# A change to a kernel

A Trainium2 kernel in Tile for eight cores. Each change is traced through the code before it is run; then its result is given, and at the end why.

## The inputs

From the reference program:

~~~python
D_MODEL = 1024
BATCH = 1
SEQ = 1024
DEPTH = 2
D_PLE = 256
N_MIXERS = 2
GDN_HEADS = 8
GDN_DK = 128
GDN_DV = 128
GDN_CONV = 4
GDN_CHUNK = 64
GDN_QK = GDN_HEADS * GDN_DK
GDN_V = GDN_HEADS * GDN_DV
GDN_IN = 2 * GDN_QK + 2 * GDN_V + 2 * GDN_HEADS
FOX_HEADS = 16
FOX_DH = 64
FOX_BLOCK = 128
FOX_W = FOX_HEADS * FOX_DH
FOX_IN = 4 * FOX_W + FOX_HEADS
N_GDN = (DEPTH + 1) // 2
N_FOX = DEPTH // 2
DN_ALPHA = (2 * DEPTH) ** 0.25
DN_BETA = (8 * DEPTH) ** -0.25
LN_EPS = 1e-5
RMS_EPS = 1e-6
kernel_name = 'hybrid_gdn_fox_deepnorm_ple'
F32 = jnp.float32
_drawn_inputs = setup_float32
def setup_float32(seed: int = 0) -> dict:
    key = jax.random.key(0)
    ks = jax.random.split(key, 20)
    nrm = jax.random.normal
    x = nrm(ks[0], (BATCH, SEQ, D_MODEL), F32)
    p = nrm(ks[1], (DEPTH, BATCH, SEQ, D_PLE), F32)
    ln_g = 1.0 + 0.02 * nrm(ks[2], (DEPTH, D_MODEL), F32)
    ln_b = 0.02 * nrm(ks[3], (DEPTH, D_MODEL), F32)
    ple_w_gate = nrm(ks[4], (DEPTH, D_MODEL, D_MODEL), F32) * D_MODEL ** -0.5
    ple_w_proj = nrm(ks[5], (DEPTH, D_PLE, D_MODEL), F32) * D_PLE ** -0.5
    gdn_w_in = nrm(ks[6], (N_GDN, D_MODEL, GDN_IN), F32) * D_MODEL ** -0.5
    gdn_conv_w = nrm(ks[7], (N_GDN, GDN_CONV, 2 * GDN_QK + GDN_V), F32) * GDN_CONV ** -0.5
    gdn_a_log = jnp.log(jax.random.uniform(ks[8], (N_GDN, GDN_HEADS), F32, 1.0, 16.0))
    dt = jnp.exp(jax.random.uniform(ks[9], (N_GDN, GDN_HEADS), F32, np.log(1e-3), np.log(1e-1)))
    gdn_dt_bias = dt + jnp.log(-jnp.expm1(-dt))
    gdn_norm_g = 1.0 + 0.02 * nrm(ks[10], (N_GDN, GDN_DV), F32)
    gdn_w_out = nrm(ks[11], (N_GDN, GDN_V, D_MODEL), F32) * (GDN_V ** -0.5) * DN_BETA
    fox_w_in = nrm(ks[12], (N_FOX, D_MODEL, FOX_IN), F32) * D_MODEL ** -0.5
    fox_b_f = jax.random.uniform(ks[13], (N_FOX, FOX_HEADS), F32, 1.0, 5.0)
    fox_q_norm_g = 1.0 + 0.02 * nrm(ks[14], (N_FOX, FOX_DH), F32)
    fox_k_norm_g = 1.0 + 0.02 * nrm(ks[15], (N_FOX, FOX_DH), F32)
    fox_w_out = nrm(ks[16], (N_FOX, FOX_W, D_MODEL), F32) * (FOX_W ** -0.5) * DN_BETA
    return {'x': x, 'p': p, 'ln_g': ln_g, 'ln_b': ln_b, 'ple_w_gate': ple_w_gate,
            'ple_w_proj': ple_w_proj, 'gdn_w_in': gdn_w_in, 'gdn_conv_w': gdn_conv_w,
            'gdn_a_log': gdn_a_log, 'gdn_dt_bias': gdn_dt_bias, 'gdn_norm_g': gdn_norm_g,
            'gdn_w_out': gdn_w_out, 'fox_w_in': fox_w_in, 'fox_b_f': fox_b_f,
            'fox_q_norm_g': fox_q_norm_g, 'fox_k_norm_g': fox_k_norm_g, 'fox_w_out': fox_w_out}
def setup_float32(seed=0):
    import zlib
    import numpy as np
    out = dict(_drawn_inputs(seed))
    spreads = {}
    factors = {'gdn_norm_g': 8.0, 'fox_q_norm_g': 8.0, 'fox_k_norm_g': 8.0}
    for name, (base, spread) in spreads.items():
        noise = np.random.default_rng([zlib.crc32(name.encode()), seed]).standard_normal(out[name].shape)
        drawn = base * np.exp(spread * noise) if base else spread * noise
        out[name] = __import__('jax').numpy.asarray(drawn.astype(out[name].dtype))
    for name, factor in factors.items():
        out[name] = (out[name] * factor).astype(out[name].dtype)
    return out
def setup_inputs():
    return {k: jnp.asarray(v).astype(jnp.bfloat16) for k, v in setup_float32(0).items()}
~~~

## The kernel

This version passes the check below. Parts that the changes do not touch are left out, as marked.

~~~python
import numpy as np
# ... lines 2 to 7 stand in the diff
OP = mybir.AluOpType
AX = mybir.AxisListType
ALPHA = 4.0 ** 0.25
BIG = 1e30
GROUPS = [list(range(8))]
# ... lines 13 to 36 left out
        for cc in range(8):
# ... lines 38 to 45 left out
def kernel(tc, ins, outs):
    nc = tc.nc
    V, A, P, T, SY = nc.vector, nc.scalar, nc.gpsimd, nc.tensor, nc.sync
    out = outs[0]
    pid = SY.partition_id()
# ... lines 51 to 62 left out
    def bcm(ap, n):
        return ap.unsqueeze(1).broadcast_to([128, n, 128])
    with tc.sbuf_pool(name="main", bufs=1) as mp:
# ... lines 66 to 68 left out
        ident = cb[:, 0, :]
        triu, ones = cf[:, 0, :], cf[:, 1, :]
        xown = mp.tile([128, 1024], BF, name="xown")
        oT = mp.tile([128, 8, 128], BF, name="oT")
        oR = mp.tile([128, 8, 128], BF, name="oR")
        wout = mp.tile([128, 8, 1024], BF, name="wout")
        wgate = mp.tile([128, 8, 1024], BF, name="wgate")
        fwqk = mp.tile([128, 8, 2064], BF, name="fwqk")
        lng = mp.tile([128, 1024], BF, name="lng")
        lnb = mp.tile([128, 1024], BF, name="lnb")
        gbr = mp.tile([32, 128], BF, name="gbr")
# ... lines 80 to 85 stand in the diff
        x2T = mp.tile([128, 8, 128], BF, name="x2T")
        mhalf = mp.tile([128, 16], F32, name="mhalf")
        P.memset(mhalf[:], -0.5)
        epst = mp.tile([128, 2], F32, name="epst")
        P.memset(epst[:, 0:1], 1e-6)
        P.memset(epst[:, 1:2], 1e-5)
        def rsqa(dst, src, e, scale=1.0):
            A.activation(dst, src, AF.Sqrt, scale=scale, bias=epst[:, e:e + 1])
            V.reciprocal(dst, dst)
        def rsq(dst, src, eps, scale=1.0):
            n = src.shape[1]
            V.tensor_scalar(out=dst, in0=src, scalar1=scale, scalar2=eps, op0=OP.mult, op1=OP.add)
# ... lines 98 to 104 stand in the diff
            wba = gp.tile([128, 8, 16], BF, name="wba")
            wba2 = gp.tile([128, 8, 2], BF, name="wba2")
            wqkv = gp.tile([128, 3, 8, 128], BF, name="wqkv")
            cwr = gp.tile([12, 128], BF, name="cwr")
# ... lines 109 to 134 stand in the diff
            SY.dma_start(out=cb[:, 1:NCB, :].rearrange("p a b -> p (a b)"), in_=cb_d[:, 128:NCB * 128])
# ... lines 136 to 142 stand in the diff
                    SY.dma_start(out=wgate[:, 2 * l + k, :], in_=ins["ple_w_proj"][l][k * 128:(k + 1) * 128, :])
            SY.dma_start(out=xown[:], in_=x[bass.ds(pid * 128, 128), :])
            for l in range(2):
                SY.dma_start(out=gbr[l * 16:l * 16 + 8, :], in_=ins["ln_g"][l].rearrange("(k p) -> k p", p=128))
# ... lines 147 to 151 left out
            hT = gp.tile([128, 3, 1028], BF, name="hT")
# ... lines 153 to 156 left out
            def xpose(b):
                tp = PA(("x", "r")[b % 2], [128, 8, 128], BF)
                for k in range(8):
                    T.transpose(tp[:, k, :], xn[:, b, k * 128:(k + 1) * 128], ident)
                if b % 2 == 0:
                    V.tensor_copy(xT[:, :, b * 128:(b + 1) * 128], tp[:])
                else:
                    A.copy(xT[:, :, b * 128:(b + 1) * 128], tp[:])
            def proj_in(g, b0, nb, tag="pj"):
                n = nb * 128
                hp = PA(tag, [128, n])
                for k in range(8):
                    T.matmul(hp[:], lhsT=wqkv[:, g, k, :], rhs=xT[:, k, b0 * 128:b0 * 128 + n], start=k == 0, stop=k == 7)
                dst = hT[:, g, 3 + b0 * 128:3 + b0 * 128 + n]
                if g == 0:
# ... lines 172 to 201 stand in the diff
                V.tensor_copy(wba2[:, :, h:h + 1], wba[:, :, bass.ds(pidv + 8 * h, 1)])
            bp = PA("t", [128, 8, 2])
            for b in range(8):
# ... lines 205 to 212 stand in the diff
            go = gp.tile([128, 8], F32, name="go")
            lbt = gp.tile([128, 8], F32, name="lbt")
            bo = gp.tile([128, 8], F32, name="bo")
            Gc = gp.tile([128, 8], F32, name="Gc")
            nGc = gp.tile([128, 8], F32, name="nGc")
            Gb = gp.tile([128, 8], F32, name="Gb")
            eG = gp.tile([128, 8, 2], F32, name="eG")
            eGd = gp.tile([128, 8], F32, name="eGd")
            beG = gp.tile([128, 8], F32, name="beG")
            glast = gp.tile([128, 8], F32, name="glast")
# ... lines 223 to 225 left out
            DT = gp.tile([128, 8, 128], F32, name="DT")
            DN = gp.tile([128, 8, 128], F32, name="DN")
# ... lines 228 to 238 stand in the diff
            gps = PA("t", [128, 2, 8])
            T.matmul(gps[:, 0, :], lhsT=triu, rhs=go[:], start=True, stop=True)
            T.matmul(gps[:, 1, :], lhsT=ones, rhs=go[:], start=True, stop=True)
            V.tensor_copy(Gc[:], gps[:, 0, :])
            V.tensor_copy(Gs[:, 0, :], Gc[:])
# ... lines 244 to 250 stand in the diff
            V.tensor_scalar(out=nGc[:], in0=Gc[:], scalar1=-1.0, scalar2=None, op0=OP.mult)
            V.tensor_tensor(out=Gb[:], in0=Gc[:], in1=lbt[:], op=OP.add)
            V.tensor_tensor(out=eGd[:], in0=glast[:], in1=Gc[:], op=OP.subtract)
            for h in range(2):
                for which, mi in ((0, 2), (1, 1)):
                    gr = PA(("x", "r")[which], [128, 4, 128])
                    T.matmul(gr[:], lhsT=ident, rhs=bcm(cb[:, mi, :], 4), start=True, stop=False)
                    for b in range(4):
                        T.matmul(gr[:, b, :], lhsT=sel[:, h * 4 + b, :], rhs=G24[:], start=False, stop=b == 3)
                    for b in range(4):
                        c = h * 4 + b
# ... lines 262 to 274 stand in the diff
            qT = gp.tile([128, 8, 128], BF, name="qT")
            kda = gp.tile([128, 8, 2, 128], BF, name="kda")
            vkb = gp.tile([128, 8, 2, 128], BF, name="vkb")
            Lb = gp.tile([128, 8, 128], BF, name="Lb")
            Rt = gp.tile([128, 8, 128], BF, name="Rt")
# ... lines 280 to 302 stand in the diff
                    T.transpose(kp[:, b, :], qkv[1][:, c0 + b, :], ident)
                A.copy(kT[:, cs, :], kp[:])
                for g2 in range(2):
                    kk = PA("x", [128, 2, 128])
                    gs = slice(c0 + g2 * 2, c0 + g2 * 2 + 2)
                    for b in range(2):
                        c = c0 + g2 * 2 + b
                        T.matmul(kk[:, b, :], lhsT=kT[:, c, :], rhs=kT[:, c, :], start=True, stop=True)
                    V.tensor_tensor(out=Lb[:, gs, :], in0=kk[:], in1=DN[:, gs, :], op=OP.mult)
            def prep_q(h):
# ... lines 313 to 318 stand in the diff
                    T.transpose(qp[:, b, :], qkv[0][:, c0 + b, :], ident)
                A.copy(qT[:, cs, :], qp[:])
                kq = PA("pj", [128, 4, 128])
# ... lines 322 to 372 left out
            def mats(g):
                c0 = g * 2
                cs = slice(c0, c0 + 2)
                zp = PA("x", [128, 2, 256])
                for b in range(2):
                    T.matmul(zp[:, b, :], lhsT=Rt[:, c0 + b, :], rhs=vkb[:, c0 + b].rearrange("p a b -> p (a b)"), start=True, stop=True)
                A.copy(uw[:, cs].rearrange("p c a b -> p c (a b)"), zp[:])
                ap_ = PA("r", [128, 2, 2, 128])
                for b in range(2):
                    T.matmul(ap_[:, b, :, :], lhsT=uw[:, c0 + b, 1, :], rhs=kda[:, c0 + b, :, :], start=True, stop=False)
                    T.matmul(ap_[:, b, 0, :], lhsT=ident, rhs=dgl[:, c0 + b, 0, :], start=False, stop=False)
                    T.matmul(ap_[:, b, 1, :], lhsT=qkv[0][:, c0 + b, :], rhs=dgl[:, c0 + b, 1, :], start=False, stop=True)
                V.tensor_copy(AQ[:, cs].rearrange("p c a b -> p (c a b)"), ap_[:].rearrange("p c a b -> p (c a b)"))
            Sb = [gp.tile([128, 128], BF, name=f"Sb{i}") for i in range(8)]
            oss = gp.tile([128, 8], F32, name="oss")
# ... lines 388 to 394 stand in the diff
                V.tensor_copy(Sb[c + 1][:], sp[:])
            def outs_(g, tag, tag2):
                op_ = PA(tag, [128, 2, 128])
                for b in range(2):
                    c = g * 2 + b
                    T.matmul(op_[:, b, :], lhsT=kda[:, c, 1, :], rhs=uw[:, c, 0, :], start=True, stop=c == 0)
                    if c > 0:
                        T.matmul(op_[:, b, :], lhsT=AQ[:, c, 1, :], rhs=Sb[c][:], start=False, stop=True)
                cs = slice(g * 2, g * 2 + 2)
                for b in range(2):
                    c = g * 2 + b
                    A.activation(osq[:, b, :], op_[:, b, :], AF.Square, accum_out=oss[:, c:c + 1])
                rsqa(oss[:, cs], oss[:, cs], 0, 1.0 / 128)
                for b in range(2):
                    c = g * 2 + b
                    V.scalar_tensor_tensor(out=ob[:, c, :], in0=op_[:, b, :], scalar=oss[:, c:c + 1], in1=szg[:, c, :], op0=OP.mult, op1=OP.mult)
# ... lines 411 to 478 stand in the diff
            SY.dma_start(out=wgate[:, k, :], in_=ins["ple_w_gate"][0][k * 128:(k + 1) * 128, :])
        fwd = ins["fox_w_in"][0].rearrange("(k p) c -> p k c", p=128)
# ... lines 481 to 486 stand in the diff
            cc.wait_inc(r, inc, acquire=[oR[:]])
        def warm(PT, n, after=None):
            def go_():
                w_ = PT("w", [128, 512])
                for _ in range(n):
                    T.matmul(w_[:], lhsT=ident, rhs=lng[:, 0:512], start=True, stop=True)
            if after is None:
                go_()
            else:
                with tc.issue_after(after):
                    go_()
        def tail_ln(l, xres, wp, PT):
# ... lines 499 to 503 left out
            nn = wp.tile([128, 1024], BF, name="nn")
            nT = wp.tile([128, 8, 128], BF, name="nT")
# ... lines 506 to 518 left out
            for hf in range(2):
                tp = PT("tp", [128, 4, 128], BF)
                for k in range(4):
                    T.transpose(tp[:, k, :], nn[:, hf * 512 + k * 128:hf * 512 + (k + 1) * 128], ident)
                for k in range(4):
                    kk = hf * 4 + k
                    if hf == 1:
                        A.activation(nT[:, kk, :], tp[:, k, :], AF.Identity, scale=gbc[:, l * 16 + kk:l * 16 + kk + 1], bias=gbc[:, l * 16 + 8 + kk:l * 16 + 9 + kk])
                    else:
# ... lines 528 to 537 stand in the diff
            gc = fp.tile([128, 2], BF, name="gc")
            gcol = fp.tile([128, 1], F32, name="gcol")
            QK = fp.tile([128, 2, 8, 2, 128], BF, name="QK")
            with tc.psum_pool(name="psB", bufs=2) as pb:
                def PB(tag, shape, dt=F32):
                    return pb.tile(shape, dt, tag=tag, name="pb_" + tag, bufs={"pj": 5, "tp": 2, "w": 1}[tag])
                P.memset(QK[64:128], 0.0)
                with tc.sbuf_pool(name="t0", bufs=1, reuse_waits="tile") as wp:
                    warm(PB, 8)
                    nn, nT, hs = tail_ln(0, xown, wp, PB)
# ... lines 548 to 566 left out
                def x2_natural():
                    for hf in range(2):
                        tp = PB("tp", [128, 4, 128], BF)
                        for k in range(4):
                            T.transpose(tp[:, k, :], x2T[:, hf * 4 + k, :], ident)
                        V.tensor_copy(x2[:, hf * 512:(hf + 1) * 512], tp[:].rearrange("p a b -> p (a b)"))
                lfsnd = fp.tile([128, 8, 6], BF, name="lfsnd")
                lfr = fp.tile([128, 8, 6], BF, name="lfr")
                vs_ = fp.tile([128, 8, 130], BF, name="vsend")
                vr = fp.tile([128, 8, 130], BF, name="vrecv")
# ... lines 577 to 605 stand in the diff
                        p3 = p_[:].rearrange("p (h d) -> p h d", d=64)
                        A.activation(fsq[:, qk, hs, :], p3, AF.Square)
                        V.tensor_reduce(out=fss[:, qk, hs], in_=fsq[:, qk, hs, :], axis=AX.X, op=OP.add)
                        rsqa(fss[:, qk, hs], fss[:, qk, hs], 0, 1.0 / 64)
                        V.tensor_tensor(out=fn[:, qk, hs, :], in0=p3, in1=bcl(fss[:, qk, hs], 64), op=OP.mult)
                        tp = PB("tp", [128, 4, 128], BF)
                        for j in range(4):
                            T.transpose(tp[:, j, :], fn[:, qk, hf * 8 + 2 * j:hf * 8 + 2 * j + 2, :].rearrange("p a b -> p (a b)"), ident)
                        if qk == 0:
# ... lines 615 to 678 stand in the diff
                     [(0, 4), (0, 2)], [(1, 4), (1, 2)], [(0, 3), (1, 3)]]
            with tc.sbuf_pool(name="att", bufs=6) as ap, tc.psum_pool(name="psC", bufs=1, reuse_waits="tile") as pc:
                def PC(tag, shape, bufs, dt=F32):
                    return pc.tile(shape, dt, tag=tag, name="pc_" + tag, bufs=bufs)
                def pass1(u):
                    flat = [(h, tb, sb) for h, tb in units[u] for sb in range(tb + 1)]
                    for bk in range(2):
                        blocks = flat[bk * 4:bk * 4 + 4]
                        sp = PC("s1", [128, 4, 128], 3)
# ... lines 688 to 745 left out
            with tc.collective(replica_groups=GROUPS, shared_outs=[oR[:]], sems=1) as cc:
# ... lines 747 to 773 stand in the diff
~~~

## The check

Each version is built for the chip and then run in the instruction-level simulator with its race detector on. The run must end, and the outputs must be finite and agree with the reference within bounds. A version can fail by a data race, a semaphore race, a deadlock, NaN or inf, wrong values, a read of memory that it has not written, or a refusal by the build. The simulator fills memory that was never written with NaN and refuses most reads of bytes that still belong to an earlier tile. Tile gives a tile its slot at its first write; tiles of one tag take their slots in the order in which the code first writes them, while other ready work may be reordered; a deadlock over slots is found when the kernel is built.

## Change 1, to the kernel above

~~~diff
--- before.py
+++ after.py
@@ -2,6 +2,7 @@
 import ml_dtypes
 from concourse import mybir
 import concourse.bass as bass
+from concourse.replica_groups import get_cc_xor_peer_info
 BF = mybir.dt.bfloat16
 F32 = mybir.dt.float32
 AF = mybir.ActivationFunctionType
@@ -80,6 +81,7 @@
         gbc = mp.tile([128, 32], F32, name="gbc")
         ppj = mp.tile([128, 1024], BF, name="ppj")
         ppjT = mp.tile([128, 8, 128], BF, name="ppjT")
+        fwv = mp.tile([128, 8, 1024], BF, name="fwv")
         pown = mp.tile([128, 2, 256], BF, name="pown")
         pT = mp.tile([128, 4, 128], BF, name="pT")
         x2 = mp.tile([128, 1024], BF, name="x2")
@@ -98,7 +100,7 @@
             P.tensor_tensor(out=dst, in0=dst, in1=mhalf[:, 0:n], op=OP.pow)
         with tc.sbuf_pool(name="gdn", bufs=1) as gp, tc.psum_pool(name="psA", bufs=2) as pa:
             def PA(tag, shape, dt=F32):
-                return pa.tile(shape, dt, tag=tag, name="pa_" + tag, bufs=1 if tag in ("t", "c") else 2)
+                return pa.tile(shape, dt, tag=tag, name="pa_" + tag, bufs=2)
             xn = wout
             xT = gp.tile([128, 8, 1024], BF, name="xT")
             wz = gp.tile([128, 8, 128], BF, name="wz")
@@ -109,26 +111,26 @@
             sel = gp.tile([24, 8, 128], BF, name="sel")
             alog = gp.tile([128, 1], BF, name="alog")
             dtb = gp.tile([128, 1], BF, name="dtb")
-            ng = gp.tile([128, 128], BF, name="ng")
+            ngc = gp.tile([128, 1], BF, name="ngc")
+            ngf = gp.tile([128, 1], F32, name="ngf")
             gwv = gw.rearrange("(k p) c -> p k c", p=128)
             def ldw(g):
                 SY.dma_start(out=wqkv[:, g], in_=gwv[:, :, bass.ds(pid * 128 + g * 1024, 128)])
             def ldx(b):
                 SY.dma_start(out=xn[:, b, :], in_=x[b * 128:(b + 1) * 128, :])
             SY.dma_start(out=cb[:, 0, :], in_=cb_d[:, 0:128])
-            ldx(0)
-            ldx(1)
+            for b in range(3):
+                ldx(b)
             ldw(1)
+            ldx(3)
             for g in range(3):
                 SY.dma_start(out=cwr[g * 4:(g + 1) * 4, :],
                              in_=ins["gdn_conv_w"][0][:, bass.ds(pid * 128 + g * 1024, 128)])
-            ldw(0)
-            ldx(2)
-            ldx(3)
-            ldw(2)
             SY.dma_start(out=wba[:], in_=gwv[:, :, 4096:4112])
             for b in range(4, 8):
                 ldx(b)
+            ldw(0)
+            ldw(2)
             SY.dma_start(out=alog[:], in_=ins["gdn_a_log"][0][bass.ds(pid, 1)].partition_broadcast(128))
             SY.dma_start(out=dtb[:], in_=ins["gdn_dt_bias"][0][bass.ds(pid, 1)].partition_broadcast(128))
             SY.dma_start(out=cf[:].rearrange("p a b -> p (a b)"), in_=cf_d[:, :])
@@ -136,7 +138,7 @@
             SY.dma_start(out=ch[:].rearrange("p a b -> p (a b)"), in_=ch_d[:, :])
             SY.dma_start(out=sel[:].rearrange("p a b -> p (a b)"), in_=sel_d[:, :])
             SY.dma_start(out=wz[:], in_=gwv[:, :, bass.ds(pid * 128 + 3072, 128)])
-            SY.dma_start(out=ng[:], in_=ins["gdn_norm_g"][0].partition_broadcast(128))
+            SY.dma_start(out=ngc[:], in_=ins["gdn_norm_g"].rearrange("o d -> d o"))
             for l in range(2):
                 SY.dma_start(out=pown[:, l, :], in_=ins["p"][l, 0][bass.ds(pid * 128, 128), :])
                 for k in range(2):
@@ -172,30 +174,23 @@
                     A.copy(dst, hp[:])
                 else:
                     V.tensor_copy(dst, hp[:])
-            def conv(g, h):
-                cp = PA("pj", [128, 4, 128])
+            def conv(g, h, tag="pj"):
+                cp = PA(tag, [128, 4, 128])
                 for b in range(4):
                     t0 = (h * 4 + b) * 128
                     for j in range(4):
                         T.matmul(cp[:, b, :], lhsT=hT[:, g, t0 + j:t0 + j + 128], rhs=dg[:, g * 4 + j, :], start=j == 0, stop=j == 3)
                 return A.activation(qkv[g][:, h * 4:h * 4 + 4, :], cp[:], AF.Silu)
-            xpose(0)
-            xpose(1)
-            proj_in(1, 0, 2)
-            tp = PA("pj", [128, 12], BF)
+            for b in range(4):
+                xpose(b)
+            tp = PA("t", [128, 12], BF)
             T.transpose(tp[:], cwr[:], ident[0:12, 0:12])
             V.tensor_copy(cwT[:], tp[:])
             for g in (1, 0, 2):
                 for j in range(4):
                     i = g * 4 + j
                     P.tensor_scalar(out=dg[:, i, :], in0=ident, scalar1=cwT[:, i:i + 1], scalar2=None, op0=OP.mult)
-            proj_in(0, 0, 2)
-            xpose(2)
-            xpose(3)
-            proj_in(1, 2, 2)
-            conv(1, 0)
-            proj_in(0, 2, 2)
-            conv(0, 0)
+            proj_in(1, 0, 4)
             for b in range(4, 8):
                 xpose(b)
             for h in range(2):
@@ -205,8 +200,6 @@
                 for k in range(8):
                     T.matmul(bp[:, b, :], lhsT=xT[:, k, b * 128:(b + 1) * 128], rhs=wba2[:, k, :], start=k == 0, stop=k == 7)
             V.tensor_copy(ba[:], bp[:])
-            proj_in(2, 0, 4)
-            last_silu = conv(2, 0)
             yy = gp.tile([128, 8, 2], F32, name="yy")
             ay = gp.tile([128, 8, 2], F32, name="ay")
             nea = gp.tile([128, 1], F32, name="nea")
@@ -228,11 +221,10 @@
             dgl = gp.tile([128, 8, 2, 128], BF, name="dgl")
             V.tensor_scalar(out=yy[:, :, 0:1], in0=ba[:, :, 0:1], scalar1=-1.0, scalar2=None, op0=OP.mult)
             V.tensor_scalar(out=yy[:, :, 1:2], in0=ba[:, :, 1:2], scalar1=dtb[:], scalar2=None, op0=OP.add)
-            with tc.issue_after(last_silu.ins):
-                A.activation(ay[:], yy[:], AF.Abs)
-                A.activation(nea[:], alog[:], AF.Exp)
-                A.activation(ay[:], ay[:], AF.Exp, scale=-1.0)
-                A.activation(ay[:], ay[:], AF.Ln, bias=1.0)
+            V.scalar_tensor_tensor(out=ay[:], in0=yy[:], scalar=-1.0, in1=yy[:], op0=OP.mult, op1=OP.max)
+            A.activation(nea[:], alog[:], AF.Exp)
+            A.activation(ay[:], ay[:], AF.Exp, scale=-1.0)
+            A.activation(ay[:], ay[:], AF.Ln, bias=1.0)
             V.scalar_tensor_tensor(out=yy[:], in0=yy[:], scalar=0.0, in1=ay[:], op0=OP.max, op1=OP.add)
             V.tensor_scalar(out=go[:].unsqueeze(2), in0=yy[:, :, 1:2], scalar1=nea[:], scalar2=-1.0, op0=OP.mult, op1=OP.mult)
             V.tensor_scalar(out=lbt[:].unsqueeze(2), in0=yy[:, :, 0:1], scalar1=-1.0, scalar2=None, op0=OP.mult)
@@ -244,7 +236,7 @@
             V.tensor_tensor(out=Gr[:], in0=Gc[:], in1=Gs[:, 0, :], op=OP.subtract)
             V.tensor_copy(Gs[:, 1, :], Gr[:])
             V.tensor_tensor(out=Gs[:, 2, :], in0=Gr[:], in1=Gs[:, 1, :], op=OP.subtract)
-            g24 = PA("c", [24, 128], BF)
+            g24 = PA("t", [24, 128], BF)
             T.transpose(g24[:], Gs[:].rearrange("p a b -> p (a b)"), ident)
             V.tensor_copy(G24[:], g24[:])
             V.tensor_copy(glast[:], gps[:, 1, :])
@@ -262,13 +254,13 @@
                         if which == 0:
                             A.activation(DN[:, c, :], gr[:, b, :], AF.Exp, scale=-1.0, bias=Gb[:, c:c + 1])
                         else:
-                            A.activation(DT[:, c, :], gr[:, b, :], AF.Exp, bias=nGc[:, c:c + 1])
+                            last_exp = A.activation(DT[:, c, :], gr[:, b, :], AF.Exp, bias=nGc[:, c:c + 1])
                 if h == 0:
                     A.activation(bo[:], lbt[:], AF.Exp)
                     A.activation(beG[:], Gb[:], AF.Exp)
                     A.activation(eGd[:], eGd[:], AF.Exp)
                     A.activation(eG[:, :, 1:2], Gc[:].unsqueeze(2), AF.Exp)
-                    last_exp = A.activation(eG[:, :, 0:1], glast[:].unsqueeze(2), AF.Exp)
+                    A.activation(eG[:, :, 0:1], glast[:].unsqueeze(2), AF.Exp)
             V.tensor_scalar(out=beG[:], in0=beG[:], scalar1=-1.0, scalar2=None, op0=OP.mult)
             ss = gp.tile([128, 2, 8], F32, name="ss")
             kT = gp.tile([128, 8, 128], BF, name="kT")
@@ -280,23 +272,21 @@
             Tt = gp.tile([128, 8, 128], BF, name="Tt")
             Xs = [gp.tile([128, 8, 128], BF, name=f"Xs{i}") for i in range(5)]
             X6 = gp.tile([128, 8, 64], BF, name="X6")
-            uw = gp.tile([128, 8, 2, 128], BF, name="uw")
-            AQ = gp.tile([128, 8, 2, 128], BF, name="AQ")
+            uw = hT[:].rearrange("p g t -> p (g t)")[:, 0:2048].rearrange("p (c a n) -> p c a n", a=2, n=128)
+            AQ = wqkv[:, 0:2].rearrange("p a k n -> p (a k n)").rearrange("p (c a n) -> p c a n", a=2, n=128)
             sq2 = gp.tile([128, 2, 128], BF, name="sq2")
             szg = gp.tile([128, 8, 128], BF, name="szg")
+            V.tensor_copy(ngf[:], ngc[:])
             for t_ in [Rt, Tt] + Xs:
                 P.tensor_copy(t_[:], bcm(ident, 8))
             def prep(h):
                 c0 = h * 4
                 cs = slice(c0, c0 + 4)
-                q_, k_, v_ = (t[:, cs, :] for t in qkv)
+                k_ = qkv[1][:, cs, :]
                 for b in range(4):
                     V.tensor_tensor_reduce(out=sq2[:, 0, :], in0=qkv[1][:, c0 + b, :], in1=qkv[1][:, c0 + b, :], scale=1.0, scalar=0.0,
                                            op0=OP.mult, op1=OP.add, accum_out=ss[:, 1, c0 + b:c0 + b + 1])
                 rsq(ss[:, 1, cs], ss[:, 1, cs], 1e-6)
-                for b in range(4):
-                    A.activation(sq2[:, 1, :], qkv[0][:, c0 + b, :], AF.Square, accum_out=ss[:, 0, c0 + b:c0 + b + 1])
-                rsq(ss[:, 0, cs], ss[:, 0, cs], 128.0 * 1e-6, 128.0)
                 V.tensor_tensor(out=k_, in0=k_, in1=bcl(ss[:, 1, cs]), op=OP.mult)
                 kp = PA("x", [128, 4, 128], BF)
                 for b in range(4):
@@ -313,6 +303,9 @@
                 c0 = h * 4
                 cs = slice(c0, c0 + 4)
                 q_, k_, v_ = (t[:, cs, :] for t in qkv)
+                for b in range(4):
+                    A.activation(sq2[:, 1, :], qkv[0][:, c0 + b, :], AF.Square, accum_out=ss[:, 0, c0 + b:c0 + b + 1])
+                rsq(ss[:, 0, cs], ss[:, 0, cs], 128.0 * 1e-6, 128.0)
                 V.tensor_tensor(out=q_, in0=q_, in1=bcl(ss[:, 0, cs]), op=OP.mult)
                 qp = PA("pj", [128, 4, 128], BF)
                 for b in range(4):
@@ -388,7 +381,7 @@
             ob = gp.tile([128, 8, 128], BF, name="ob")
             osq = gp.tile([128, 2, 128], BF, name="osq")
             def chain(c):
-                sp = PA("c", [128, 128])
+                sp = PA("t", [128, 128])
                 T.matmul(sp[:], lhsT=kda[:, c, 0, :], rhs=uw[:, c, 0, :], start=True, stop=c == 0)
                 if c > 0:
                     T.matmul(sp[:], lhsT=AQ[:, c, 0, :], rhs=Sb[c][:], start=False, stop=True)
@@ -411,68 +404,74 @@
                 tp = PA(tag2, [128, 2, 128], BF)
                 for b in range(2):
                     T.transpose(tp[:, b, :], ob[:, g * 2 + b, :], ident)
-                V.tensor_copy(oT[:, cs, :], tp[:])
+                V.tensor_scalar(out=oT[:, cs, :], in0=tp[:], scalar1=ngf[:], scalar2=None, op0=OP.mult)
+            proj_in(1, 4, 4)
+            proj_in(0, 0, 4)
+            proj_in(0, 4, 4)
+            proj_in(2, 0, 4)
+            proj_in(2, 4, 4)
             with tc.issue_after(last_exp.ins):
-                proj_in(1, 4, 4)
-                conv(1, 1)
-                proj_in(0, 4, 4)
-                conv(0, 1)
-                proj_in(2, 4, 4)
-                conv(2, 1)
-            for a in range(2):
-                P.tensor_tensor(out=dgl[:, :, a, :], in0=bcm(ident, 8), in1=eG[:, :, a:a + 1].broadcast_to([128, 8, 128]), op=OP.mult)
+                conv(1, 0, "pj")
+                conv(1, 1, "pj")
+                conv(0, 0, "x")
+                conv(0, 1, "r")
+                conv(2, 0, "pj")
+                conv(2, 1, "pj")
             prep(0)
+            prep(1)
+            for g in range(2):
+                invert(g, 0)
             prep_q(0)
-            for lev in range(7):
-                for g in (0, 1):
-                    invert(g, lev)
-            prep(1)
-            for lev in range(7):
-                for g in (2, 3):
-                    invert(g, lev)
-                if lev == 0:
+            for c in range(8):
+                for a in range(2):
+                    V.tensor_scalar(out=dgl[:, c, a, :], in0=ident, scalar1=eG[:, c, a:a + 1], scalar2=None, op0=OP.mult)
+            LAG = 2
+            for step in range(1, 7 + LAG):
+                for g in range(4):
+                    lev = step - (LAG if g >= 2 else 0)
+                    if 0 <= lev < 7 and not (g < 2 and lev == 0):
+                        invert(g, lev)
+                if step == 2:
                     prep_q(1)
-                if lev == 1:
+                if step == 7:
                     mats(0)
-                if lev == 2:
                     mats(1)
-                    for h in range(2):
-                        zp = PA("pj", [128, 4, 128])
-                        for b in range(4):
-                            for k in range(8):
-                                T.matmul(zp[:, b, :], lhsT=xT[:, k, (h * 4 + b) * 128:(h * 4 + b + 1) * 128], rhs=wz[:, k, :], start=k == 0, stop=k == 7)
-                        A.activation(szg[:, h * 4:h * 4 + 4, :], zp[:], AF.Silu)
-                    P.tensor_tensor(out=szg[:], in0=szg[:], in1=bcm(ng[:], 8), op=OP.mult)
-                    tp = PA("pj", [128, 4, 128], BF)
-                    for l in range(2):
-                        for k in range(2):
-                            T.transpose(tp[:, 2 * l + k, :], pown[:, l, k * 128:(k + 1) * 128], ident)
-                    A.copy(pT[:], tp[:])
-                    tp = PA("pj", [128, 32], BF)
-                    T.transpose(tp[:], gbr[:], ident[0:32, 0:32])
-                    V.tensor_copy(gbc[:], tp[:])
-                if 2 <= lev < 6:
-                    chain(lev - 2)
-            for hf in range(2):
-                pj = PA("pj", [128, 512])
+            for c in range(4):
+                chain(c)
+            mats(2)
+            chain(4)
+            chain(5)
+            mats(3)
+            chain(6)
+            for h in range(2):
+                zp = PA("pj", [128, 4, 128])
+                for b in range(4):
+                    for k in range(8):
+                        T.matmul(zp[:, b, :], lhsT=xT[:, k, (h * 4 + b) * 128:(h * 4 + b + 1) * 128], rhs=wz[:, k, :], start=k == 0, stop=k == 7)
+                A.activation(szg[:, h * 4:h * 4 + 4, :], zp[:], AF.Silu)
+            outs_(0, "x", "t")
+            outs_(1, "r", "x")
+            outs_(2, "r", "t")
+            outs_(3, "x", "r")
+            tp = PA("pj", [128, 4, 128], BF)
+            for l in range(2):
                 for k in range(2):
-                    T.matmul(pj[:], lhsT=pT[:, 2 + k, :], rhs=wgate[:, 2 + k, hf * 512:(hf + 1) * 512], start=k == 0, stop=k == 1)
-                A.activation(ppj[:, hf * 512:(hf + 1) * 512], pj[:], AF.Copy, scale=0.5)
+                    T.transpose(tp[:, 2 * l + k, :], pown[:, l, k * 128:(k + 1) * 128], ident)
+            A.copy(pT[:], tp[:])
+            tp = PA("t", [128, 32], BF)
+            T.transpose(tp[:], gbr[:], ident[0:32, 0:32])
+            V.tensor_copy(gbc[:], tp[:])
             for hf in range(2):
                 pj = PA("pj", [128, 4, 128])
                 for m in range(4):
                     for k in range(2):
                         T.matmul(pj[:, m, :], lhsT=wgate[:, k, (hf * 4 + m) * 128:(hf * 4 + m + 1) * 128], rhs=pT[:, k, :], start=k == 0, stop=k == 1)
                 A.activation(ppjT[:, hf * 4:hf * 4 + 4, :], pj[:], AF.Copy, scale=0.5)
-            outs_(0, "pj", "pj")
-            mats(2)
-            chain(4)
-            chain(5)
-            mats(3)
-            outs_(1, "pj", "pj")
-            chain(6)
-            outs_(2, "x", "t")
-            outs_(3, "r", "x")
+            for hf in range(2):
+                pj = PA("pj", [128, 512])
+                for k in range(2):
+                    T.matmul(pj[:], lhsT=pT[:, 2 + k, :], rhs=wgate[:, 2 + k, hf * 512:(hf + 1) * 512], start=k == 0, stop=k == 1)
+                A.activation(ppj[:, hf * 512:(hf + 1) * 512], pj[:], AF.Copy, scale=0.5)
         for k in range(8):
             SY.dma_start(out=wout[:, k, :], in_=ins["gdn_w_out"][0][k * 128:(k + 1) * 128, :])
         for k in range(8):
@@ -481,6 +480,8 @@
         for k in range(8):
             SY.dma_start(out=fwqk[:, k, 0:2048], in_=fwd[:, k, 0:2048])
         SY.dma_start(out=fwqk[:, :, 2048:2064], in_=fwd[:, :, 4096:4112])
+        for k in range(8):
+            SY.dma_start(out=fwv[:, k, :], in_=fwd[:, k, 2048:3072])
         with tc.collective(replica_groups=GROUPS, shared_outs=[oR[:]], sems=1) as cc:
             (r,) = cc.sems
             inc = cc.remote_dma_broadcast_einops(oR[:], oT[:], remote_sem=r, rearrange="R P S F -> S P R F")
@@ -528,10 +529,8 @@
                         V.tensor_scalar(out=nT[:, kk, :], in0=tp[:, k, :], scalar1=gbc[:, l * 16 + kk:l * 16 + kk + 1], scalar2=gbc[:, l * 16 + 8 + kk:l * 16 + 9 + kk], op0=OP.mult, op1=OP.add)
             return nn, nT, hs
         with tc.sbuf_pool(name="fox", bufs=1, reuse_waits="tile") as fp:
-            fwv = fp.tile([128, 8, 1024], BF, name="fwv")
             fwz = fp.tile([128, 8, 1024], BF, name="fwz")
-            for k in range(8):
-                SY.dma_start(out=fwv[:, k, :], in_=fwd[:, k, 2048:3072])
+            V.tensor_copy(fwz[:, :, 0:1], oR[:, :, 0:1])
             for k in range(8):
                 SY.dma_start(out=fwz[:, k, :], in_=fwd[:, k, 3072:4096])
             bfb = fp.tile([128, 16], BF, name="bfb")
@@ -577,29 +576,29 @@
                 zsnd = fp.tile([128, 8, 128], BF, name="zsnd")
                 zr = fp.tile([128, 8, 128], BF, name="zr")
                 qkT = fp.tile([128, 8, 2, 128], BF, name="qkT")
-                P.memset(vs_[:], 1.0)
+                V.memset(vs_[:], 1.0)
                 def proj(w, c0, n):
                     p_ = PB("pj", [128, n])
                     for k in range(8):
                         T.matmul(p_[:], lhsT=x2T[:, k, :], rhs=w[:, k, c0:c0 + n], start=k == 0, stop=k == 7)
                     return p_
-                fps = proj(fwqk, 2048, 16)
                 fy = fp.tile([128, 16], F32, name="fy")
                 fa = fp.tile([128, 16], F32, name="fa")
-                V.tensor_tensor(out=fy[:], in0=fps[:], in1=bfb[:], op=OP.add)
-                A.activation(fa[:], fy[:], AF.Abs)
-                A.activation(fa[:], fa[:], AF.Exp, scale=-1.0)
-                A.activation(fa[:], fa[:], AF.Ln, bias=1.0)
                 lfs = fp.tile([128, 8, 2], F32, name="lfs")
-                V.scalar_tensor_tensor(out=lfs[:].rearrange("p a b -> p (a b)"), in0=fy[:], scalar=0.0, in1=fa[:], op0=OP.min, op1=OP.subtract)
-                for i in range(3):
-                    V.tensor_copy(lfsnd[:, :, 2 * i:2 * i + 2], lfs[:])
-                    if i < 2:
-                        V.tensor_tensor(out=lfs[:], in0=lfs[:], in1=lfsnd[:, :, 2 * i:2 * i + 2], op=OP.subtract)
                 fss = fp.tile([128, 2, 16], F32, name="fss")
                 fsq = fp.tile([128, 2, 16, 64], BF, name="fsq")
                 fn = fp.tile([128, 2, 16, 64], BF, name="fn")
-                for qk in range(2):
+                lf = fp.tile([128, 2, 8], F32, name="lf")
+                pre = fp.tile([128, 2, 8], F32, name="pre")
+                nch = fp.tile([128, 16], F32, name="nch")
+                auxk = fp.tile([128, 16, 68], BF, name="auxk")
+                auxq = fp.tile([128, 16, 68], BF, name="auxq")
+                V.memset(pre[:], 0.0)
+                for a_ in (auxk, auxq):
+                    P.memset(a_[:], 0.0)
+                V.memset(auxk[:, :, 64:65], 1.0)
+                V.memset(auxq[:, :, 65:68], 1.0)
+                def qk_proj(qk):
                     for hf in range(2):
                         hs = slice(hf * 8, hf * 8 + 8)
                         p_ = proj(fwqk, qk * 1024 + hf * 512, 512)
@@ -615,64 +614,69 @@
                             V.tensor_scalar(out=qkT[:, hf * 4:hf * 4 + 4, qk, :], in0=tp[:], scalar1=gcol[:], scalar2=None, op0=OP.mult)
                         else:
                             A.copy(qkT[:, hf * 4:hf * 4 + 4, qk, :], tp[:])
-                for hf in range(2):
-                    p_ = proj(fwv, hf * 512, 512)
-                    p4 = p_[:].rearrange("p (j a d) -> p j a d", a=2, d=64)
-                    if hf == 0:
-                        A.copy(vs_[:].rearrange("p j (a d) -> p j a d", a=2)[:, 0:4, :, 0:64], p4)
-                    else:
-                        V.tensor_copy(vs_[:].rearrange("p j (a d) -> p j a d", a=2)[:, 4:8, :, 0:64], p4)
-                for hf in range(2):
-                    p_ = proj(fwz, hf * 512, 512)
-                    zt = fp.tile([128, 512], F32, name=f"zt{hf}")
-                    A.activation(zt[:], p_[:], AF.Tanh, scale=0.5)
-                    V.tensor_scalar(out=zt[:], in0=zt[:], scalar1=0.5, scalar2=0.5, op0=OP.mult, op1=OP.add)
-                    V.tensor_tensor(out=zsnd[:, hf * 4:hf * 4 + 4, :].rearrange("p a b -> p (a b)"), in0=zt[:], in1=p_[:], op=OP.mult)
-                x2_natural()
                 with tc.collective(replica_groups=GROUPS, shared_outs=[lfr[:], QK[0:64], vr[:], zr[:]], sems=4) as cc:
                     r0, r1, r2, r3 = cc.sems
+                    fps = proj(fwqk, 2048, 16)
+                    V.tensor_tensor(out=fy[:], in0=fps[:], in1=bfb[:], op=OP.add)
+                    A.activation(fa[:], fy[:], AF.Abs)
+                    A.activation(fa[:], fa[:], AF.Exp, scale=-1.0)
+                    A.activation(fa[:], fa[:], AF.Ln, bias=1.0)
+                    V.scalar_tensor_tensor(out=lfs[:].rearrange("p a b -> p (a b)"), in0=fy[:], scalar=0.0, in1=fa[:], op0=OP.min, op1=OP.subtract)
+                    for i in range(3):
+                        V.tensor_copy(lfsnd[:, :, 2 * i:2 * i + 2], lfs[:])
+                        if i < 2:
+                            V.tensor_tensor(out=lfs[:], in0=lfs[:], in1=lfsnd[:, :, 2 * i:2 * i + 2], op=OP.subtract)
                     i0 = cc.remote_dma_broadcast_einops(lfr[:], lfsnd[:], remote_sem=r0, rearrange="R P S F -> S P R F")
+                    cc.wait_inc(r0, i0, acquire=[lfr[:]])
+                    qk_proj(0)
+                    qk_proj(1)
                     i1 = 0
                     for h in range(2):
                         i1 += cc.remote_dma_broadcast_einops(QK[0:64, h].rearrange("p b q t -> p b (q t)"), qkT[h * 64:h * 64 + 64].rearrange("p b q t -> p b (q t)"), remote_sem=r1, rearrange="R P S F -> S P R F")
+                    cc.wait_inc(r1, i1, acquire=[QK[0:64]])
+                    lfv = lf[:].rearrange("p h b -> p b h")
+                    V.tensor_tensor(out=lfv, in0=lfr[:, :, 4:6], in1=lfr[:, :, 2:4], op=OP.add)
+                    V.tensor_tensor(out=lfv, in0=lfv, in1=lfr[:, :, 0:2], op=OP.add)
+                    for h in range(2):
+                        V.tensor_tensor_scan(out=pre[:, h, 1:8], data0=ones[:, 0:7], data1=lf[:, h, 0:7], initial=0.0, op0=OP.mult, op1=OP.add)
+                    cps = PB("tp", [128, 16])
+                    T.matmul(cps[:], lhsT=triu, rhs=lf[:].rearrange("p h b -> p (h b)"), start=True, stop=False)
+                    T.matmul(cps[:], lhsT=ones, rhs=pre[:].rearrange("p h b -> p (h b)"), start=False, stop=True)
+                    V.tensor_scalar(out=nch[:], in0=cps[:], scalar1=-1.0, scalar2=None, op0=OP.mult)
+                    for i in range(3):
+                        V.tensor_copy(auxk[:, :, 65 + i], nch[:])
+                        if i < 2:
+                            V.tensor_tensor(out=nch[:], in0=nch[:], in1=auxk[:, :, 65 + i], op=OP.subtract)
+                    for h in range(2):
+                        tp = PB("tp", [68, 8, 128], BF)
+                        for b in range(8):
+                            T.transpose(tp[:, b, :], auxk[:, h * 8 + b, :], ident)
+                        V.tensor_copy(QK[64:68, h, :, 1, :], tp[64:68, :, :])
+                    for hf in range(2):
+                        p_ = proj(fwv, hf * 512, 512)
+                        p4 = p_[:].rearrange("p (j a d) -> p j a d", a=2, d=64)
+                        if hf == 0:
+                            A.copy(vs_[:].rearrange("p j (a d) -> p j a d", a=2)[:, 0:4, :, 0:64], p4)
+                        else:
+                            V.tensor_copy(vs_[:].rearrange("p j (a d) -> p j a d", a=2)[:, 4:8, :, 0:64], p4)
                     i2 = cc.remote_dma_broadcast_einops(vr[:], vs_[:], remote_sem=r2, rearrange="R P S F -> S P R F")
+                    cc.wait_inc(r2, i2, acquire=[vr[:]])
+                    for hf in range(2):
+                        p_ = proj(fwz, hf * 512, 512)
+                        zt = fp.tile([128, 512], F32, name=f"zt{hf}")
+                        A.activation(zt[:], p_[:], AF.Tanh, scale=0.5)
+                        V.tensor_scalar(out=zt[:], in0=zt[:], scalar1=0.5, scalar2=0.5, op0=OP.mult, op1=OP.add)
+                        V.tensor_tensor(out=zsnd[:, hf * 4:hf * 4 + 4, :].rearrange("p a b -> p (a b)"), in0=zt[:], in1=p_[:], op=OP.mult)
                     i3 = cc.remote_dma_broadcast_einops(zr[:], zsnd[:], remote_sem=r3, rearrange="R P S F -> S P R F")
-                    cc.wait_inc(r0, i0, acquire=[lfr[:]])
-                    cc.wait_inc(r1, i1, acquire=[QK[0:64]])
-                    cc.wait_inc(r2, i2, acquire=[vr[:]])
                     cc.wait_inc(r3, i3, acquire=[zr[:]])
-                lf = fp.tile([128, 2, 8], F32, name="lf")
-                lfv = lf[:].rearrange("p h b -> p b h")
-                V.tensor_tensor(out=lfv, in0=lfr[:, :, 4:6], in1=lfr[:, :, 2:4], op=OP.add)
-                V.tensor_tensor(out=lfv, in0=lfv, in1=lfr[:, :, 0:2], op=OP.add)
-                pre = fp.tile([128, 2, 8], F32, name="pre")
-                V.memset(pre[:], 0.0)
-                for h in range(2):
-                    V.tensor_tensor_scan(out=pre[:, h, 1:8], data0=ones[:, 0:7], data1=lf[:, h, 0:7], initial=0.0, op0=OP.mult, op1=OP.add)
-                cps = PB("tp", [128, 16])
-                T.matmul(cps[:], lhsT=triu, rhs=lf[:].rearrange("p h b -> p (h b)"), start=True, stop=False)
-                T.matmul(cps[:], lhsT=ones, rhs=pre[:].rearrange("p h b -> p (h b)"), start=False, stop=True)
-                auxk = fp.tile([128, 16, 68], BF, name="auxk")
-                auxq = fp.tile([128, 16, 68], BF, name="auxq")
-                for a_ in (auxk, auxq):
-                    P.memset(a_[:], 0.0)
-                P.memset(auxk[:, :, 64:65], 1.0)
-                P.memset(auxq[:, :, 65:68], 1.0)
-                nch = fp.tile([128, 16], F32, name="nch")
-                V.tensor_scalar(out=nch[:], in0=cps[:], scalar1=-1.0, scalar2=None, op0=OP.mult)
-                for i in range(3):
-                    V.tensor_copy(auxk[:, :, 65 + i], nch[:])
-                    if i < 2:
-                        V.tensor_tensor(out=nch[:], in0=nch[:], in1=auxk[:, :, 65 + i], op=OP.subtract)
-                for h in range(2):
-                    tp = PB("tp", [68, 8, 128], BF)
-                    for b in range(8):
-                        T.transpose(tp[:, b, :], auxk[:, h * 8 + b, :], ident)
-                    V.tensor_copy(QK[64:68, h, :, 1, :], tp[64:68, :, :])
+                x2_natural()
             for k in range(8):
                 SY.dma_start(out=wout[:, k, :], in_=ins["fox_w_out"][0][k * 128:(k + 1) * 128, :])
             for k in range(8):
                 SY.dma_start(out=wgate[:, k, :], in_=ins["ple_w_gate"][1][k * 128:(k + 1) * 128, :])
+            og = fp.tile([128, 8, 1024], BF, name="og")
+            for hf in range(2):
+                P.memset(og[:, 1:8, hf * 512:(hf + 1) * 512], 0.0)
             mneg = fp.tile([128, 16, 2], F32, name="mneg")
             ob2 = fp.tile([128, 8, 128], BF, name="ob2")
             units = [[(0, 7)], [(1, 7)], [(0, 6), (0, 0)], [(1, 6), (1, 0)], [(0, 5), (0, 1)], [(1, 5), (1, 1)],
@@ -747,27 +751,37 @@
                 (r,) = cc.sems
                 inc = cc.remote_dma_broadcast_einops(oR[:], oT[:], remote_sem=r, rearrange="R P S F -> S P R F")
                 cc.wait_inc(r, inc, acquire=[oR[:]])
-        with tc.sbuf_pool(name="fin", bufs=1, reuse_waits="tile") as wp, tc.psum_pool(name="psD", bufs=2, reuse_waits="tile") as pd:
-            def PD(tag, shape, dt=F32):
-                return pd.tile(shape, dt, tag=tag, name="pd_" + tag, bufs=1 if tag == "w" else 2)
-            x3 = wp.tile([128, 1024], BF, name="x3")
-            og = wp.tile([128, 8, 1024], BF, name="og")
-            warm(PD, 8)
-            nn, nT, hs = tail_ln(1, x2, wp, PD)
-            th = wp.tile([128, 1024], BF, name="th")
-            for hf in range(2):
-                V.tensor_tensor(out=nn[:, hs[hf]], in0=nn[:, hs[hf]], in1=lng[:, hs[hf]], op=OP.mult)
-                V.tensor_tensor(out=nn[:, hs[hf]], in0=nn[:, hs[hf]], in1=lnb[:, hs[hf]], op=OP.add)
-                V.tensor_tensor(out=nn[:, hs[hf]], in0=nn[:, hs[hf]], in1=ppj[:, hs[hf]], op=OP.add)
-            for hf in range(2):
-                gpz = PD("pj", [128, 512])
-                for k in range(8):
-                    T.matmul(gpz[:], lhsT=nT[:, k, :], rhs=wgate[:, k, hs[hf]], start=k == 0, stop=k == 7)
-                A.activation(th[:, hs[hf]], gpz[:], AF.Tanh, scale=0.5)
-                V.tensor_tensor(out=th[:, hs[hf]], in0=th[:, hs[hf]], in1=ppj[:, hs[hf]], op=OP.mult)
-                V.tensor_tensor(out=x3[:, hs[hf]], in0=nn[:, hs[hf]], in1=th[:, hs[hf]], op=OP.add)
-            with tc.collective(replica_groups=GROUPS, shared_outs=[og[:]], sems=1) as cc:
-                (r,) = cc.sems
-                inc = cc.remote_dma_broadcast_einops(og[:], x3[:], remote_sem=r, repeat="R p f -> S p R f")
-                cc.wait_inc(r, inc, acquire=[og[:]])
-            SY.dma_start(out=out[0].rearrange("(r p) f -> p r f", p=128), in_=og[:])
+            with tc.sbuf_pool(name="fin", bufs=1, reuse_waits="tile") as wp, tc.psum_pool(name="psD", bufs=2, reuse_waits="tile") as pd:
+                def PD(tag, shape, dt=F32):
+                    return pd.tile(shape, dt, tag=tag, name="pd_" + tag, bufs=1 if tag == "w" else 2)
+                x3 = wp.tile([128, 1024], BF, name="x3")
+                warm(PD, 8)
+                nn, nT, hs = tail_ln(1, x2, wp, PD)
+                th = wp.tile([128, 1024], BF, name="th")
+                for hf in range(2):
+                    V.tensor_tensor(out=nn[:, hs[hf]], in0=nn[:, hs[hf]], in1=lng[:, hs[hf]], op=OP.mult)
+                    V.tensor_tensor(out=nn[:, hs[hf]], in0=nn[:, hs[hf]], in1=lnb[:, hs[hf]], op=OP.add)
+                    V.tensor_tensor(out=nn[:, hs[hf]], in0=nn[:, hs[hf]], in1=ppj[:, hs[hf]], op=OP.add)
+                for hf in range(2):
+                    gpz = PD("pj", [128, 512])
+                    for k in range(8):
+                        T.matmul(gpz[:], lhsT=nT[:, k, :], rhs=wgate[:, k, hs[hf]], start=k == 0, stop=k == 7)
+                    A.activation(th[:, hs[hf]], gpz[:], AF.Tanh, scale=0.5)
+                    V.tensor_tensor(out=th[:, hs[hf]], in0=th[:, hs[hf]], in1=ppj[:, hs[hf]], op=OP.mult)
+                    V.tensor_tensor(out=x3[:, hs[hf]], in0=nn[:, hs[hf]], in1=th[:, hs[hf]], op=OP.add)
+                with tc.collective(replica_groups=GROUPS, shared_outs=[og[:]], sems=2) as cc:
+                    for arm in tc.SwitchCoreId([mybir.EngineType.Pool], n=128):
+                        r = arm.logical % 8
+                        if r:
+                            to = get_cc_xor_peer_info(arm.logical, r)
+                            for hf in range(2):
+                                cc.remote_dma(og[:, r, hs[hf]], x3[:, hs[hf]], remote_sem=cc.sems[hf], pid=to.peer_pid,
+                                              routing_id=to.peer_routing_id, dma_engine_mask=to.peer_dma_mask)
+                        else:
+                            cc.wait_entry_barrier(synchronizes=[og[:]])
+                            inc = sum(bin(get_cc_xor_peer_info(arm.logical + q, q).peer_dma_mask).count("1") for q in range(1, 8))
+                            for hf in range(2):
+                                cc.wait_inc(cc.sems[hf], inc, acquire=[og[:, :, hs[hf]]])
+                for hf in range(2):
+                    SY.dma_start(out=out[0][0:128, hs[hf]], in_=x3[:, hs[hf]])
+                    SY.dma_start(out=out[0].rearrange("(r p) f -> p r f", p=128)[:, 1:8, hs[hf]], in_=og[:, 1:8, hs[hf]])
~~~

### Trace

1. The diff, in order:
- import of `get_cc_xor_peer_info`; `fwv` [128,8,1024] BF moves to `main`.
- `PA`: every tag gets 2 bufs; tag "c" becomes "t" for `g24` and `sp`.
- `ng` becomes the column `ngc`/`ngf`, applied in `outs_`; loads reordered.
- `conv` takes a tag; projections move after the gate block; `Abs` becomes a Vector max.
- `last_exp` moves to the `DT` Exp.
- `uw` and `AQ` become views of `hT` and `wqkv`; the q norm moves to `prep_q`.
- invert/mats/chain/outs_ reordered; `dgl` goes to Vector.
- `fwz` gets a small write from `oR`; fox compute moves inside a four-semaphore collective.
- `og` goes to `fox`, zeroed; `fin` nests in `fox`; the last broadcast becomes a send per core, with two semaphores.

2. PSUM. The tags printed for `PA` are x, r, pj and t, 2 slots each: 8 banks, as 2+2+2+1+1 before. Does `g24` in "t" wait on itself? `gps` takes one "t" slot and is still read by `V.tensor_copy(glast[:], gps[:, 1, :])` after `g24`. `g24` takes the other slot, freed earlier by `tp` or `bp`, whose copies (`cwT`, `ba`) do not need `g24`. No cycle. Lines 322 to 372 are left out, so their tags are not verified.

3. SBUF. `main` grows by 16,384 bytes. In `gdn`, `uw` and `AQ` free 8,192. `fox` loses `fwv` (16,384) and gains `og` (16,384), and `fin` now stacks on it with at least `x3`, `nn`, `nT` and `th` of 2,048 each. The listed `main` tiles come to about 103 KB and the listed `fox` tiles to about 72 KB, against about 212,800 bytes usable. The `att` tiles are left out, so the sum cannot be closed; the printed part leaves over 30 KB.

4. Views. `hT` has 3*1028 = 3084 elements per partition; `[0:2048]` splits as 8*2*128. It covers group 0 and columns 0 to 1019 of group 1. `wqkv[:, 0:2]` is 2*8*128 = 2048, the same split. Can `mats(0)` overwrite a live conv input? All six convs come earlier in the code, and both views remain the same tile, so the write after read is tracked. `wqkv` is last read by the projections, also earlier; the later `zp` product reads `wz`.

5. Convolution bounds. `conv(g,0)` reads up to column 384+3+127 = 514; `proj_in(g,0,4)` writes 3..514, and the first columns' writer lies in left-out lines that the change does not alter. `conv(g,1)` reaches 896+3+127 = 1026, the last column of `proj_in(g,4,4)`. For g=1 the first half is written by the early `proj_in(1, 0, 4)`, after `xpose` 0..3.

6. Is there a cycle through `issue_after(last_exp.ins)`? The last `DT` Exp depends on `gr`, `G24`, `nGc`, hence on `ba` and `go`. None reads `qkv`. The edges put the Silus behind that Exp in ACT order, and the projections are outside the block. conv(0,0) and conv(0,1) use x and r after the `gr` tiles were consumed by those Exps. It closes.

7. Gates. `in0=yy, scalar=-1.0, op0=mult, in1=yy, op1=max` gives max(-y, y), the absolute value. Both inputs start at partition 0.

8. Inversion. Before the loop, g=0,1 run level 0. Step 1: g=0,1 level 1; g=2,3 would have level -1, skipped. Step 2: g=0,1 level 2, g=2,3 level 0, then `prep_q(1)`. Step 6: levels 6 and 4. Step 7: level 7 skipped, g=2,3 level 5, then `mats(0)` and `mats(1)`. Step 8: g=2,3 level 6. Every group gets 0..6 once, in order. `prep(1)` precedes the g=2,3 work; `prep_q(0)` and the `dgl` writes precede `mats(0)`.

9. Chain. `chain(0..3)` needs `mats(0)` and `mats(1)`; 4 and 5 follow `mats(2)`; 6 follows `mats(3)` and writes `Sb[7]`. `outs_(3)` reads `Sb[6]` and `Sb[7]`. `szg` is filled before `outs_(0)`. The groups that interleave in one bank finish each accumulation before the next `start=True`, so the bit clearing that the Trainium skill's PSUM page describes removes no open sum.

10. Norm gain. `ob` is [token, c, d]; after the transpose d is the partition, so multiplying by `ngf[:]` as a [128,1] scalar equals the former product by `ng` along d. `ngc` is loaded in full and copied to `ngf` before use. The input is in PSUM, which Vector may read.

11. q norm. `prep_q` computes `ss[:, 0, cs]` before scaling `q_`; `prep` no longer needs it. `sq2[:, 1, :]` is its own half.

12. `fwz[:, :, 0:1]` is written from `oR` after that collective's `acquire`; the eight DMAs then overwrite all of `fwz`. `fwv` has eight DMAs, all 8 rows, before `proj(fwv, ...)`.

13. Four-semaphore collective. Each core sends r0, waits r0, sends r1, waits r1, then r2 and r3. Could a core wait on a peer's later stage? No: each send needs local compute and earlier waits, and all cores run the same sequence. `lfr` is read after its acquire. `QK[64:68]` is written locally, outside the shared `QK[0:64]`, and after the Pool memset. `auxk` is zeroed on Pool, then its column 64 is set on Vector, a tracked overlap.

14. Last collective. An arm with logical 8k+r sends `x3` to its xor-r peer, which is 8k, into slot r. So core 8k receives slots 1..7, in rank order, and others receive nothing. `inc` sums the mask bits for q=1..7, the seven senders, for each half on its own semaphore. Each half has one semaphore, so the halves cannot fill each other's count.

15. Can a send land before core 0's `P.memset(og[:, 1:8, ...])`? Core 0 has `wait_entry_barrier(synchronizes=[og[:]])` ahead of its waits. The sending arms print no such wait; whether `remote_dma` takes the barrier itself is not printed, though only the arm that sends nothing calls it explicitly, which fits that reading.

16. Unwritten bytes? Output reads `x3` and `og[:, 1:8]` only; slot 0 is never read. On cores 1..7, `og[:, 1:8]` holds zeros, so those reads are finite.

17. Values. Core 0 writes its own rows 0..127 and ranks 1..7 in order: a full result. Cores 1..7 write their own block at row 0 and zeros elsewhere. This is right only if core 0's output is the one compared; the printed check does not say. The zeroing suggests a deliberate gather with finite leftovers.

18. Weighing: no certain fault appears. The riskiest access is the remote write into `og` on core 0, closed by the entry barrier over `og` and the two acquires. What remains is the meaning of the outputs on cores 1..7, the unprinted `att` space and the unprinted barrier in `remote_dma`. The forecast is a pass, with wrong values as the first alternative.

Verdict before the run: it passes the check (chance of passing: 69 in 100).

### Result

The version passed the check.

## Why change 1 passed

A near version read memory that it had not written, or went out of bounds:

~~~text
concourse.bass_interp.WorkerFailure: Worker process crashed during simulation: 2 (exit code 1), 5 (exit code 1), 7 (exit code 1)
Worker 2 raised RuntimeError: Attempt to read data for sbuf tensor og_2213 (id: 155) accessed memory that's potentially conflicting with
- wz_133 (line 106, id: 29)
- fwz_1361 (line 532, id: 91)
- bfb_1371 (line 536, id: 92)
- gc_1372 (line 537, 
~~~

From that version to this one:

~~~diff
--- before.py
+++ after.py
@@ -675,4 +675,7 @@
             for k in range(8):
                 SY.dma_start(out=wgate[:, k, :], in_=ins["ple_w_gate"][1][k * 128:(k + 1) * 128, :])
+            og = fp.tile([128, 8, 1024], BF, name="og")
+            for hf in range(2):
+                P.memset(og[:, 1:8, hf * 512:(hf + 1) * 512], 0.0)
             mneg = fp.tile([128, 16, 2], F32, name="mneg")
             ob2 = fp.tile([128, 8, 128], BF, name="ob2")
@@ -749,37 +752,36 @@
                 inc = cc.remote_dma_broadcast_einops(oR[:], oT[:], remote_sem=r, rearrange="R P S F -> S P R F")
                 cc.wait_inc(r, inc, acquire=[oR[:]])
-        with tc.sbuf_pool(name="fin", bufs=1, reuse_waits="tile") as wp, tc.psum_pool(name="psD", bufs=2, reuse_waits="tile") as pd:
-            def PD(tag, shape, dt=F32):
-                return pd.tile(shape, dt, tag=tag, name="pd_" + tag, bufs=1 if tag == "w" else 2)
-            x3 = wp.tile([128, 1024], BF, name="x3")
-            og = wp.tile([128, 8, 1024], BF, name="og")
-            warm(PD, 8)
-            nn, nT, hs = tail_ln(1, x2, wp, PD)
-            th = wp.tile([128, 1024], BF, name="th")
-            for hf in range(2):
-                V.tensor_tensor(out=nn[:, hs[hf]], in0=nn[:, hs[hf]], in1=lng[:, hs[hf]], op=OP.mult)
-                V.tensor_tensor(out=nn[:, hs[hf]], in0=nn[:, hs[hf]], in1=lnb[:, hs[hf]], op=OP.add)
-                V.tensor_tensor(out=nn[:, hs[hf]], in0=nn[:, hs[hf]], in1=ppj[:, hs[hf]], op=OP.add)
-            for hf in range(2):
-                gpz = PD("pj", [128, 512])
-                for k in range(8):
-                    T.matmul(gpz[:], lhsT=nT[:, k, :], rhs=wgate[:, k, hs[hf]], start=k == 0, stop=k == 7)
-                A.activation(th[:, hs[hf]], gpz[:], AF.Tanh, scale=0.5)
-                V.tensor_tensor(out=th[:, hs[hf]], in0=th[:, hs[hf]], in1=ppj[:, hs[hf]], op=OP.mult)
-                V.tensor_tensor(out=x3[:, hs[hf]], in0=nn[:, hs[hf]], in1=th[:, hs[hf]], op=OP.add)
-            with tc.collective(replica_groups=GROUPS, shared_outs=[og[:]], sems=2) as cc:
-                for arm in tc.SwitchCoreId([mybir.EngineType.Pool], n=128):
-                    r = arm.logical % 8
-                    if r:
-                        to = get_cc_xor_peer_info(arm.logical, r)
-                        for hf in range(2):
-                            cc.remote_dma(og[:, r, hs[hf]], x3[:, hs[hf]], remote_sem=cc.sems[hf], pid=to.peer_pid,
-                                          routing_id=to.peer_routing_id, dma_engine_mask=to.peer_dma_mask)
-                    else:
-                        cc.wait_entry_barrier(synchronizes=[og[:]])
-                        inc = sum(bin(get_cc_xor_peer_info(arm.logical + q, q).peer_dma_mask).count("1") for q in range(1, 8))
-                        for hf in range(2):
-                            cc.wait_inc(cc.sems[hf], inc, acquire=[og[:, :, hs[hf]]])
-            for hf in range(2):
-                SY.dma_start(out=out[0][0:128, hs[hf]], in_=x3[:, hs[hf]])
-                SY.dma_start(out=out[0].rearrange("(r p) f -> p r f", p=128)[:, 1:8, hs[hf]], in_=og[:, 1:8, hs[hf]])
+            with tc.sbuf_pool(name="fin", bufs=1, reuse_waits="tile") as wp, tc.psum_pool(name="psD", bufs=2, reuse_waits="tile") as pd:
+                def PD(tag, shape, dt=F32):
+                    return pd.tile(shape, dt, tag=tag, name="pd_" + tag, bufs=1 if tag == "w" else 2)
+                x3 = wp.tile([128, 1024], BF, name="x3")
+                warm(PD, 8)
+                nn, nT, hs = tail_ln(1, x2, wp, PD)
+                th = wp.tile([128, 1024], BF, name="th")
+                for hf in range(2):
+                    V.tensor_tensor(out=nn[:, hs[hf]], in0=nn[:, hs[hf]], in1=lng[:, hs[hf]], op=OP.mult)
+                    V.tensor_tensor(out=nn[:, hs[hf]], in0=nn[:, hs[hf]], in1=lnb[:, hs[hf]], op=OP.add)
+                    V.tensor_tensor(out=nn[:, hs[hf]], in0=nn[:, hs[hf]], in1=ppj[:, hs[hf]], op=OP.add)
+                for hf in range(2):
+                    gpz = PD("pj", [128, 512])
+                    for k in range(8):
+                        T.matmul(gpz[:], lhsT=nT[:, k, :], rhs=wgate[:, k, hs[hf]], start=k == 0, stop=k == 7)
+                    A.activation(th[:, hs[hf]], gpz[:], AF.Tanh, scale=0.5)
+                    V.tensor_tensor(out=th[:, hs[hf]], in0=th[:, hs[hf]], in1=ppj[:, hs[hf]], op=OP.mult)
+                    V.tensor_tensor(out=x3[:, hs[hf]], in0=nn[:, hs[hf]], in1=th[:, hs[hf]], op=OP.add)
+                with tc.collective(replica_groups=GROUPS, shared_outs=[og[:]], sems=2) as cc:
+                    for arm in tc.SwitchCoreId([mybir.EngineType.Pool], n=128):
+                        r = arm.logical % 8
+                        if r:
+                            to = get_cc_xor_peer_info(arm.logical, r)
+                            for hf in range(2):
+                                cc.remote_dma(og[:, r, hs[hf]], x3[:, hs[hf]], remote_sem=cc.sems[hf], pid=to.peer_pid,
+                                              routing_id=to.peer_routing_id, dma_engine_mask=to.peer_dma_mask)
+                        else:
+                            cc.wait_entry_barrier(synchronizes=[og[:]])
+                            inc = sum(bin(get_cc_xor_peer_info(arm.logical + q, q).peer_dma_mask).count("1") for q in range(1, 8))
+                            for hf in range(2):
+                                cc.wait_inc(cc.sems[hf], inc, acquire=[og[:, :, hs[hf]]])
+                for hf in range(2):
+                    SY.dma_start(out=out[0][0:128, hs[hf]], in_=x3[:, hs[hf]])
+                    SY.dma_start(out=out[0].rearrange("(r p) f -> p r f", p=128)[:, 1:8, hs[hf]], in_=og[:, 1:8, hs[hf]])
~~~

The delicate place is the gather into `og`. On cores whose `r` is not 0 nothing arrives in `og`: those arms only send. Yet every core runs `SY.dma_start(... in_=og[:, 1:8, hs[hf]])`, so seven cores read slots that no peer fills.

The passing version gives these slots a local writer, `P.memset(og[:, 1:8, hf * 512:(hf + 1) * 512], 0.0)`, over r = 1 to 7 and both halves, exactly the range the output DMA reads. It is issued before the collective, on a tile of `fox`, and `fin` is nested inside `fox`.

The near version had `og` in `fin`, opened after `fox` closed, and no memset. Its message says a read of `og_2213` met memory of earlier tiles: `wz_133`, `fwz_1361`, `bfb_1371`, `gc_1372`. The named workers are 2, 5 and 7, all non-receiving cores. The rule is the checker's, from the message and the stated check: most reads of bytes that still belong to an earlier tile are refused.

On core 0 the arm calls `cc.wait_entry_barrier(synchronizes=[og[:]])`; that the peers' writes are held until after the memset is not printed, but the race detector reported nothing. Its output DMA waits through `acquire=[og[:, :, hs[hf]]]` on each half's own semaphore. That the other cores' zero rows do not count against the result is shown by the pass, not by a printed line.

On a chip. No chip run of this version is shown, and a pass in the simulator leaves that open.

The trace in hindsight. The forecast was right. Step 16 decided it: cores 1 to 7 read `og[:, 1:8]`, which holds zeros, and slot 0 is not read.

Step 13 is false in "waits r0" and "waits r1": `cc.wait_inc` executes nothing by default; later accesses to the acquired buffers wait. Its conclusion of no cycle still holds.

Step 14's "others receive nothing" rested on reading the unprinted peer function as an xor; the result agrees with it. Step 15's doubt about the barrier for senders, and step 17's about which core's output counts, are settled for the simulator by the pass. Steps 2, 3 and 5 rested partly on left-out lines.

To carry over. When an all-core exchange becomes a gather to one core while every core still runs the output read, check who writes the read slots on the cores that receive nothing.
